# A change to a kernel

A Trainium2 kernel in raw Bass. Each change is traced through the code before it is run; then its result is given, and at the end why.

## The inputs

From the reference program:

~~~python
D_MODEL = 1024
BATCH = 1
SEQ = 512
DEPTH = 1
HEAD_DIM = 64
H_NSA = 4
H_DIL = 6
H_SB = 6
DIL_PAIRS = ((128, 1), (512, 4), (2048, 16))
N_DIL_GROUPS = len(DIL_PAIRS)
H_PER_DIL = H_DIL // N_DIL_GROUPS
CMP_LEN = 32
CMP_STRIDE = 16
CMP_HIDDEN = 128
SEL_BLOCK = 64
SEL_TOPK = 16
WIN_NSA = 512
Q_BLOCK = 128
D_FF = 4 * D_MODEL
N_SOFTMAX_HEADS = H_NSA + H_DIL
RMS_EPS = 1e-6
NEG_INF = -1e30
FORCE_BONUS = 1e4
NSA_Q_W = H_NSA * HEAD_DIM
NSA_KV_W = 6 * HEAD_DIM
NSA_GATE_W = 3 * H_NSA
DIL_W = 3 * H_DIL * HEAD_DIM
SB_W = 3 * H_SB * HEAD_DIM
D_PROJ = NSA_Q_W + NSA_KV_W + NSA_GATE_W + DIL_W + SB_W
PROJ_SPLITS = (NSA_Q_W, NSA_Q_W + NSA_KV_W, NSA_Q_W + NSA_KV_W + NSA_GATE_W,
               NSA_Q_W + NSA_KV_W + NSA_GATE_W + DIL_W)
D_CAT = (H_NSA + H_PER_DIL + H_SB) * HEAD_DIM
DEPTH_2 = 2
CHUNK = 64
N_MIXERS = 2
RWKV_HEAD = 64
RWKV_HEADS = D_MODEL // RWKV_HEAD
DECAY_LORA = 64
AAA_LORA = 64
MV_LORA = 32
GATE_LORA = 160
GN_EPS = 64e-5
CONV_WIDTH = 31
def setup_inputs(seed=0):
    out = dict(first_inputs(seed))
    for name, value in second_inputs(seed + 1).items():
        if name != "x":
            out[name + "_2"] = value
    return out
def setup_inputs(seed=0):
    import zlib
    import numpy as np
    out = dict(_drawn_inputs(seed))
    spreads = {}
    factors = {'norm_mix': 3.493,
     'qk_gain_nsa': 8.0,
     'qk_gain_dil': 8.0,
     'cmp_pe': 2.995,
     'mem_norm_g_2': 8.0,
     'norm_xattn_g_2': 8.0,
     'rwkv_w1_2': 3.434,
     'rwkv_w2_2': 3.43,
     'rwkv_ln_g_2': 3.316,
     'rwkv_ln_b_2': 8.0,
     'conv_b_in_2': 7.59,
     'conv_dw_b_2': 4.285,
     'conv_ln_g_2': 2.875,
     'conv_ln_b_2': 8.0,
     'conv_b_out_2': 5.16}
    for name, (base, spread) in spreads.items():
        noise = np.random.default_rng([zlib.crc32(name.encode()), seed]).standard_normal(out[name].shape)
        drawn = base * np.exp(spread * noise) if base else spread * noise
        out[name] = jnp.asarray(drawn.astype(out[name].dtype))
    for name, factor in factors.items():
        out[name] = (out[name] * factor).astype(out[name].dtype)
    return out
~~~

## The kernel

This version passes the check below. Parts that the changes do not touch are left out, as marked.

~~~python
from contextlib import ExitStack
import numpy as np
import concourse.bass as bass
from concourse import mybir
F32 = mybir.dt.float32
F32R = mybir.dt.float32r
ACT = mybir.ActivationFunctionType
ALU = mybir.AluOpType
AX = mybir.AxisListType
P = 128
T = 512
D = 1024
KD = D // P
HD = 64
NB = T // P
# ... lines 16 to 43 left out
WIDE = 66
# ... lines 45 to 81 left out
        self.chunk = 0
        self.first = self.limit = 0
# ... lines 84 to 122 left out
class Start:
# ... lines 124 to 139 left out
    def sync(self, sp):
        k = self.k
        for m in range(KD):
            sp.dma_start(k.x[:, m, :], self.a["x"][:, m, :]).then_inc(self.landed[m].sem, 16)
            if m % 2:
                n = m // 2
                sp.dma_start(k.raw[:, n, :], k.wall[k.first + n]).then_inc(self.slots[n].sem, 16)
    def tensor(self, pe):
        pe.wait_ge(self.made.sem, self.made(2 + len(self.EPS)))
    def scalar(self, act):
# ... lines 150 to 154 left out
        for m in range(KD):
            act.wait_ge(self.landed[m].sem, self.landed[m](16))
            act.activation(self.hs.hi[:, m, :], k.x[:, m, :], ACT.Copy, scale=k.vec("norm_mix", m)).then_inc(hi.sem, 1)
# ... lines 158 to 160 left out
            if m in (1, 3):
                n = m // 2
                act.wait_ge(self.slots[n].sem, self.slots[n](16))
                act.activation(k.w.hi[:, n, :], k.raw[:, n, :], ACT.Copy).then_inc(self.hi.sem, 1)
# ... lines 165 to 187 left out
    def gpsimd(self, g):
        k = self.k
        sq, ac, hi, lo = self.marks
        for m in range(KD):
# ... lines 192 to 194 left out
            else:
                g.wait_ge(ac.sem, ac(m))
                g.tensor_tensor(k.squares[:, :], k.squares[:, :], self.sq[:, m % 2, :], ALU.add).then_inc(ac.sem, 1)
# ... lines 198 to 203 left out
    k.first, k.limit = k.chunk, k.chunk + n_chunks
# ... lines 205 to 223 left out
class Linear:
# ... lines 225 to 228 left out
        self.width, self.feed, self.norm, self.bank, self.ready, self.unroll = width, feed, norm, bank, ready, unroll
# ... lines 230 to 239 left out
        self.chunk, self.c0 = k.chunk, k.chunk - k.first
# ... lines 241 to 274 left out
    def tensor(self, pe):
# ... lines 276 to 279 left out
        def sums(out, n, q, c, first, last):
# ... lines 281 to 336 left out
    def packed_tile(self, pe, m, out):
        kt, src, width = self.kt, self.src, self.width
        used, lo_r = self.marks[0], self.marks[3]
        for q in range(kt):
            n, place = divmod(m * kt + q, 8)
# ... lines 342 to 354 left out
    def split_hi(self, e, i, n):
# ... lines 356 to 360 left out
        e.activation(self.w.hi[:, s, :], self.raw[:, s, :], ACT.Copy).then_inc(hi_r.sem, 1)
# ... lines 362 to 367 left out
        used, through = self.marks[0], (m + 1) * self.kt
# ... lines 369 to 436 left out
def run(k, *stages):
    with k.nc.Block() as block:
        @block.sync
        def _(sp):
# ... lines 441 to 443 left out
        def _(pe):
# ... lines 445 to 447 left out
        def _(act):
# ... lines 449 to 451 left out
        def _(g):
# ... lines 453 to 455 left out
        def _(v):
# ... lines 457 to 464 left out
def copy_out(k, out, scale=1.0, width=T):
    used, free = k.marks("chunk_used", "bank_free")
    def act(e, i, j):
        e.wait_ge(used.sem, used(i * 4 + (j + 1)))
        e.activation(dyn(out, i * 4 + j)[:, 0:width], k.ps[:, j, 0:width], ACT.Copy, scale=scale).then_inc(free.sem, 1)
    return act
class ClosingTile:
# ... lines 472 to 474 left out
        self.k, self.last = k, last
# ... lines 476 to 479 left out
    def side(self, pe, h, after):
        k, last, m = self.k, self.last, KD - 1
# ... lines 482 to 484 left out
        for q in range(kt):
            n, place = divmod(m * kt + q, 8)
# ... lines 487 to 499 left out
    def sums(self, pe, h):
# ... lines 501 to 512 left out
    def tile(self, pe):
        k, last = self.k, self.last
        pe.wait_ge(last.evicted.sem, last.evicted(KD - 4 + RING))
        self.side(pe, 0, {})
        pe.wait_ge(last.added.sem, last.added(KD - 1))
        for b in range(4):
            pe.matmul(k.ps[:, 4 + b, 0:1], k.squares[:, b * P:(b + 1) * P], k.ones[:, 0:1], start=True, stop=False)
        pe.wait_ge(last.evicted.sem, last.evicted(KD - 1 + RING))
# ... lines 521 to 523 left out
    def squares(self, act):
        k, (product, added, squared, summed, root, inverse, spread) = self.k, self.closing
        act.wait_ge(self.last.added.sem, self.last.added(KD - 2))
        for h in range(2):
            act.wait_ge(added.sem, added(h + 1))
            act.activation(self.last.squared[:, 1, self.SIDES[h]], k.x[:, KD - 1, self.SIDES[h]], ACT.Square).then_inc(squared.sem, 1)
# ... lines 530 to 532 left out
    def evict(self, v, h):
# ... lines 534 to 536 left out
        else:
            used = self.last.marks[0]
            v.wait_ge(used.sem, used(KD * self.last.kt // 8))
        x = self.k.x[:, KD - 1, self.SIDES[h]]
        v.tensor_tensor(x, x, self.k.ps[:, 3 - h, self.SIDES[h]], ALU.add).then_inc(added.sem, 1)
# ... lines 542 to 554 left out
def residual(k, kt, src, tmp, per=1, bias=None, squares=True, gain=None, feed=None, early=None, bank=0, ready=None, prev=None,
# ... lines 556 to 582 left out
    def act(e, i, j):
# ... lines 584 to 594 left out
        e.activation(ahead.hi[:, m, :], k.x[:, m, :], ACT.Copy, scale=k.vec(gain, m)).then_inc(hi_r.sem, 1)
        e.activation(sqt[:, m % 2, :], k.x[:, m, :], ACT.Square).then_inc(sq.sem, 1)
    def pool(e, i, j):
# ... lines 598 to 603 left out
        else:
            e.wait_ge(ac.sem, ac(m))
            e.tensor_tensor(k.squares[:, :], k.squares[:, :], sqt[:, m % 2, :], ALU.add).then_inc(ac.sem, 1)
# ... lines 607 to 616 left out
class Projection:
# ... lines 618 to 633 left out
        for names, count in ((("gate_w_loaded",), 32), (("normed", "gate_sums"), KD), (("gates_made", "gates_masked"), 1),
                             (("transposed", "transposed_out"), 3),
                             (("z_ready", "softplus_log", "softplus_raw", "softplus_ready", "log_weights", "weights_raw",
                               "weights_ready"), n), (("softplus_steps",), 2 * n), (("sb_out", "sb_out_taken", "sb_out_hi"), self.H)):
            k.advance(count, *names)
    def linear(self, hs, ready):
        return Linear(self.k, N_PROJ, KD, hs, act=self.in_scalar, vector=self.in_vector, pool=self.in_pool,
                      fill=self.in_tensor, unroll=True, norm=True, ready=ready)
    def wait(self, e, name, n):
        e.wait_ge(self.s[name].sem, self.s[name](n))
    def done(self, ins, name, n=1):
        ins.then_inc(self.s[name].sem, n)
# ... lines 646 to 653 left out
        h, part = self.step(t)
# ... lines 655 to 673 left out
        h, part = self.step(t)
# ... lines 675 to 698 left out
        h, part = self.step(t)
# ... lines 700 to 704 left out
        h, part = self.step(4 * i + j)
# ... lines 706 to 746 left out
    def place(self, u):
        return 4 * (u // 4) + self.order(u // 4).index(u)
# ... lines 749 to 766 left out
    def accumulate(self, pe, u):
        k, (h, kb) = self.k, self.sticks[u]
        self.wait(pe, "softplus_ready", u + 1)
        mm = pe.matmul(k.ps[:, self.bank(u), 0:T - kb * P], k.negtri, self.cut(self.sp, u, T - kb * P), start=False,
                       stop=(kb == 3), skip_group_check=True)
        for later in range(kb + 1, 4):
            mm = pe.matmul(k.ps[:, self.bank(u), (later - kb) * P:T - kb * P], k.negones[:, :],
                           self.cut(self.sp, 4 * h + 3 - later, T - later * P), start=False, stop=(later == 3),
                           skip_group_check=True)
        self.done(mm, "log_weights")
    def values(self, pe, h):
        o = 64 * (h % 2)
        self.wait(pe, "weights_ready", 4 * h + 4)
        for kb in range(4):
            mm = pe.matmul(self.k.ps[o:o + 64, 4, kb * P:T], self.vt[:, kb, 4 + h // 2, o:o + 64],
                           self.cut(self.at, 4 * h + 3 - kb, T - kb * P), start=(kb == 0), stop=(kb == 3),
                           skip_group_check=True)
        self.done(mm, "sb_out")
    def absolutes(self, act, h):
        for u in self.order(h):
            w = T - self.sticks[u][1] * P
            self.wait(act, "z_ready", self.place(u) + 1)
# ... lines 789 to 792 left out
        for u in self.order(h):
            t = self.cut(self.sp, u, T - self.sticks[u][1] * P)
            self.wait(act, "softplus_steps", 4 * h + self.place(u) + 1)
# ... lines 796 to 833 left out
def prepare_mixers(k, a, pr, vt, far, kc, vc):
# ... lines 835 to 842 left out
    placed, w2_ld = k.sig("positions_loaded", "last_loaded")
    with k.tile("hn_sq", [P, 4, T], F32) as sq, k.tile("hn_rt", [P, 2, T], F32) as rt, \
# ... lines 845 to 849 left out
        def _(sp):
            c = CST["fan"]
            sp.dma_start(pos[:, :], a["cmp_pe"]).then_inc(placed.sem, 16)
# ... lines 853 to 857 left out
        def _(pe):
# ... lines 859 to 908 left out
        def _(act):
# ... lines 910 to 924 left out
            act.activation(hid_t[:, :, 0:N_CMP], k.ps[:, 3, 0:128].rearrange("p (c n) -> p c n", c=2)[:, :, 0:N_CMP],
                           ACT.Copy).then_inc(hc.sem, 1)
# ... lines 927 to 932 left out
        def _(v):
            v.wait_ge(placed.sem, placed(16))
            kv = pr[:, T_CMP, :].rearrange("p (n j) -> p j n", j=16)
            for half in range(2):
                v.tensor_tensor(raw[:, 16 * half:16 * half + 16, :], kv[:, :, half:half + N_CMP],
                                pos[:, 16 * half:16 * half + 16].unsqueeze(2).to_broadcast([P, 16, N_CMP]),
                                ALU.add).then_inc(raw_r.sem, 1)
# ... lines 940 to 959 left out
def softmax_mixers(k, pr, vt, gates, dist, dist_cmp, kc, vc, cat):
# ... lines 961 to 969 left out
    U = len(units)
# ... lines 971 to 973 left out
    part = Linear(k, KD, 3, Halves(cat.hi[:, 3:6, :], cat.lo[:, 3:6, :]), packed=True, unroll=True)
    added = part.marks[1]
    with k.tile("sm_p", [P, U - 4, T - P], F32) as p_even, k.tile("sm_pc", [P, 2, 4, 32], F32) as p_cmp, \
         k.tile("sm_st", [P, 2, 6, 32], F32) as st, nc.Block() as block:
        pt = vt[:, :, 4:7, :]
        NM, L, W, E, NMM, EL = range(6)
# ... lines 980 to 993 left out
        def _(sp):
            part.sync(sp)
        @block.tensor
        def _(pe):
# ... lines 998 to 1001 left out
            def scores(qb, u):
                g = qb * U + u
                qt, half, key = units[u][:3]
# ... lines 1005 to 1061 left out
        def _(v):
# ... lines 1063 to 1099 left out
            def taken(qb, n):
                m = 2 * qb + n
                part.wait_summed(v, m)
                v.tensor_tensor(k.x[:, m, :], k.x[:, m, :], k.ps[:, between(qb, n) % 4, :], ALU.add).then_inc(added.sem, 1)
            def sums(qb, i):
# ... lines 1105 to 1136 left out
        def _(act):
# ... lines 1138 to 1154 left out
            for qb in range(NB):
                for u in range(U):
# ... lines 1157 to 1162 left out
                    act.activation(pt[0:r, 0:nblk, g % 3, :], k.ps[0:r, 4 + g % 2, 0:nblk * P].rearrange(
                        "p (b t) -> p b t", b=nblk), ACT.Copy).then_inc(pt_r.sem, 1)
# ... lines 1165 to 1176 left out
        def _(gp):
# ... lines 1178 to 1195 left out
def first_block(k, a):
    nc = k.nc
    with ExitStack() as outer:
# ... lines 1199 to 1226 left out
        with nc.Block() as block:
            @block.vector
            def _(v):
# ... lines 1230 to 1238 left out
def mlp(k, room, hid, tmp, ready, early):
    half = F1 // P // 2
# ... lines 1241 to 1259 left out
        stages.append(Linear(k, half, KD, k.ahead, act=act, vector=vector, norm=(n == 0), bank=4, prev=KD,
                             ready=ready if n == 0 else None))
# ... lines 1262 to 1264 left out
        stages.append(residual(k, half, hid, tmp, per=2, squares=(n == 1), ready=made, prev=half, early=early if n else None))
    return stages
class Feed:
    def __init__(self, rec, i, whole, before=None):
        self.k, self.rec, self.i, self.whole, self.before = rec.k, rec, i, whole, before
# ... lines 1270 to 1273 left out
    def base(self, act, m):
# ... lines 1275 to 1279 left out
        act.activation(self.whole[:, m % self.n, :], rec.h[:, m, :], ACT.Copy, scale=rec.keep(self.i, m)).then_inc(based.sem, 1)
# ... lines 1281 to 1286 left out
    def rounded(self, act, m):
# ... lines 1288 to 1291 left out
        act.activation(self.rec.xs.hi[:, m, :], self.whole[:, m % self.n, :], ACT.Copy).then_inc(hi.sem, 1)
# ... lines 1293 to 1297 left out
class MixInputs:
# ... lines 1299 to 1345 left out
    def vector(self, v):
# ... lines 1347 to 1361 left out
        for m in range(KD):
# ... lines 1363 to 1365 left out
            for n, i in enumerate((1, 4, 5)):
# ... lines 1367 to 1369 left out
                rec.done(v.scalar_tensor_tensor(out, rec.h[:, m, 0:T - 1], k.vec("mu", 8 * i + m), out, ALU.mult, ALU.add),
# ... lines 1371 to 1375 left out
class Recurrence:
    C = 8
    L = 64
    ORDER = (0, 4, 1, 5, 2, 6, 3, 7)
    def __init__(self, k, a, low):
# ... lines 1381 to 1383 left out
        self.h, self.vv = at(64).tile("h", KD, T), at(64).tile("vv", KD, T)
        self.RA, self.decay = at(80).tile("RA", 2, KD, T), at(80).tile("decay", KD, NB, P)
        self.K, self.first = at(112).tile("K", KD, T), at(112).tile("xm_first", KD, T)
# ... lines 1387 to 1397 left out
        self.E, self.Em, self.t0 = s.tile("E", 2, self.C, self.L + 1), s.tile("Em", 2, self.C, self.L + 1), at(172).tile("t0", T)
        s = at(151)
        self.outer, self.Ta = s.tile("outer", 2, 256), s.tile("Ta", 8, 32)
        self.bonus = s.tile("bonus_rows", T)
# ... lines 1402 to 1404 left out
        self.U, self.AX, self.PM = late.tile("U", 8, 64), late.tile("AX", 2, NB, P), late.tile("PM", 8, 320)
        self.KT, self.VT, self.GX = late.tile("KT", NB, P), late.tile("VT", NB, P), late.tile("GX", 2, NB, P)
        self.W, self.Q, self.S = late.tile("W", NB, 2, 64), late.tile("Q", NB, 2, 64), late.tile("S", self.C, 64)
        self.wide = late.tile("spread_late", D)
        self.turned = (self.q1, self.q2), (late.tile("blocks4", 32, 32), late.tile("blocks5", 32, 32))
        assert late.at <= low + 64 * 1024
        self.m = {n: k.marks(n) for n in (
            "lora_loaded", "lora_based", "lora_mixed", "mix_used", "lora_inner", "h_made", "constant_made",
            "heads_summed", "kk_root", "kk_inverse", "rate_sums", "rates", "rate_gains",
# ... lines 1414 to 1420 stand in the diff
        k.advance(3, "zeroed")
    def wait(self, e, name, n):
        e.wait_ge(self.m[name].sem, self.m[name](n))
    def done(self, ins, name, n=1):
        ins.then_inc(self.m[name].sem, n)
    def half(self, hh):
        return slice(64 * hh, 64 * hh + 64)
    def chunk(self, i):
        return slice(i * P, (i + 1) * P)
    def keep(self, i, m):
        return self.keeps[:, 8 * i + m:8 * i + m + 1]
    def load(self, e):
        for dst, src in ((self.lora_a[:, :, :], self.a["lora_a"]), (self.wb[:, :, :], self.a["lora_b"][:, 0:2, :]),
                         (self.spread[0:WIDE, :], self.a["consts"][0:WIDE, CST["spread"]:CST["spread"] + D])):
            self.done(e.dma_start(dst, src), "lora_loaded", 16)
    def build(self):
        k = self.k
        used, self.free = k.marks("chunk_used", "bank_free")
        self.feed_k = Feed(self, 2, self.first)
# ... lines 1440 to 1452 left out
    def sync(self, sp):
        sp.wait_ge(self.v_used.sem, self.v_used(KD))
        self.done(sp.dma_start(self.wide[0:WIDE, :], self.a["consts"][0:WIDE, CST["spread"]:CST["spread"] + D]),
# ... lines 1456 to 1474 left out
    def heads_sum(self, pe, m):
        pe.wait_ge(self.k_free.sem, self.k_free(m + 1 + RING))
        self.done(pe.matmul(self.k.ps[0:WIDE, 7, :], self.k.own(m), self.sq[:, m % 2, :], start=(m == 0),
                            stop=(m == KD - 1)), "heads_summed")
    def keys_tensor(self, pe, t):
        k, wait, done = self.k, self.wait, self.done
# ... lines 1481 to 1495 left out
        k, wait, done = self.k, self.wait, self.done
# ... lines 1497 to 1562 left out
        k, wait, done = self.k, self.wait, self.done
# ... lines 1564 to 1571 left out
        k, wait, done = self.k, self.wait, self.done
# ... lines 1573 to 1583 left out
        wait, done = self.wait, self.done
# ... lines 1585 to 1588 left out
        wait, done = self.wait, self.done
# ... lines 1590 to 1604 left out
        k, wait, done = self.k, self.wait, self.done
# ... lines 1606 to 1642 left out
        k, wait = self.k, self.wait
# ... lines 1644 to 1653 left out
    def gather(self, act, p):
# ... lines 1655 to 1661 left out
        for g in range(4):
            s = slice(32 * g, 32 * g + 32)
            self.done(act.activation(blocks[s, :, at].rearrange("p t u -> p u t"),
                                     k.ps[s, 4:6, :].rearrange("p b (u t) -> p (b u) t", u=4)[:, :, s], ACT.Copy),
                      "gathered")
    def values_scalar(self, act, i, j):
        k, wait, done = self.k, self.wait, self.done
# ... lines 1669 to 1675 left out
        act.activation(self.vv[:, t, :], k.ps[:, j, :], ACT.Copy).then_inc(self.v_free.sem, 1)
        for p in ((1,), (3,), (4,), (6,), (), (), (), ())[t]:
            if p == 4:
                wait(act, "bonus_sums", KD)
                done(act.activation(self.bonus[0:WIDE, :], k.ps[0:WIDE, 7, :], ACT.Copy), "bonus_kept")
            self.gather(act, p)
    def solve_steps(self, v, batch):
        wait, done = self.wait, self.done
# ... lines 1684 to 1694 left out
        for s in range(31):
# ... lines 1696 to 1701 left out
            done(v.tensor_tensor(x[:, s + 1:32, 0:cols], x[:, s + 1:32, 0:cols], tmp, ALU.add), "solve")
# ... lines 1703 to 1707 left out
        turned, straight = self.turned[batch]
        done(v.transpose(turned[:, :, :], x[:, :, :]), "solve")
        done(v.transpose(straight[:, :, :], x[:, :, :].rearrange("p t s -> p s t")), "solve")
        yield
    def place(self, g, p):
        wait, done = self.wait, self.done
# ... lines 1714 to 1719 stand in the diff
            s, o = slice(32 * b, 32 * b + 32), 32 * (b % 2)
            done(g.tensor_copy(self.Tt[s, :, o:o + 32], turned[s, :, at].rearrange("p t u -> p u t")), "placed")
        for b in (0, 2):
            s = slice(32 * b, 32 * b + 32)
            done(g.tensor_copy(self.Ta[s, :, :], straight[s, :, at].rearrange("p t u -> p u t")), "placed")
    def tokens_tensor(self, pe, p, first, last):
        k, wait, done = self.k, self.wait, self.done
        if first:
            pass
        elif p == 0:
            wait(pe, "gathered", 4 * KD)
            wait(pe, "bonus_kept", 1)
# ... lines 1732 to 1740 stand in the diff
            for i in range(NB):
                mm = pe.transpose(k.ps[:, 3 + n, self.chunk(i)], src[:, self.chunk(i)], k.ident)
            done(mm, "by_token")
    def tokens_scalar(self, act, p):
        k, wait, done = self.k, self.wait, self.done
        if p == 0:
# ... lines 1747 to 1749 left out
        for n in range(4):
            wait(act, "by_token", 4 * p + n + 1)
            sums = k.ps[:, 3 + n, :]
            if n == 0:
                out, sums = self.AX[:, :, :, 0:64], sums.rearrange("p (i h c) -> p h i c", i=NB, h=2)
            elif n == 1:
                out = self.PM[:, :, 0:64].rearrange("p (h i) c -> p h i c", h=2)
                sums = sums.rearrange("p (i h c) -> p h i c", i=NB, h=2)
            else:
                out, sums = (self.KT, self.VT)[n - 2][:, :, :], sums.rearrange("p (i t) -> p i t", i=NB)
            done(act.activation(out, sums, ACT.Copy), "by_token_taken")
    def product_bank(self, i, hh):
        return ((7, 0), (3, 4))[i // 2][hh]
    def products_tensor(self, pe, p, part):
        k, wait, done = self.k, self.wait, self.done
        if part == 0:
            if p:
                wait(pe, "solved_taken", 2 * p)
            wait(pe, "vec", 4 * p + 4)
        else:
            wait(pe, "by_token_taken", 4 * p + 2)
        for i in (2 * part, 2 * part + 1):
            for n, src in enumerate((self.rate, self.K)):
                for e, hh in ((0, 0), (1, 1), (1, 0), (0, 1)):
                    o, at = self.half(hh), slice(P * i + 64 * e, P * i + 64 * e + 64)
                    c = 256 * (i % 2) + 128 * n
                    mm = pe.matmul(k.ps[self.half(e), self.product_bank(i, hh), c:c + P], src[o, p, at],
                                   self.RA[o, :, p, at], start=True, stop=True)
        done(mm, "products")
    def masks_vector(self, v, p, part):
        k, wait, done = self.k, self.wait, self.done
        wait(v, "products", 2 * p + part + 1)
        for hh in range(2):
# ... lines 1783 to 1807 stand in the diff
        for q in range(8):
            for e in range(2):
                o = self.half(e)
                mm = pe.matmul(k.ps[o, 6, 256 + 32 * q:256 + 32 * q + 32], self.U[o, q, :], self.Tt[o, q, 32:64], start=True,
                               stop=True)
# ... lines 1813 to 1820 stand in the diff
                for e in range(2):
                    o = self.half(e)
                    mm = pe.matmul(k.ps[o, (7, 0)[part], c:c + P], self.Tt[o, NB * hh + i, :], self.AX[o, hh, i, :], start=True,
                                   stop=True)
        done(mm, "solved")
    def moves_tensor(self, pe, p, part):
        k, wait, done = self.k, self.wait, self.done
        wait(pe, "solved_taken", 2 * p + part + 1)
        for i in (2 * part, 2 * part + 1):
            for e, hh in ((0, 0), (1, 1), (1, 0), (0, 1)):
                o = self.half(e)
                mm = pe.matmul(k.ps[self.half(hh), 3 + e, self.chunk(i)], self.GX[o, hh, i, 0:64], self.PM[o, NB * hh + i, 0:P],
                               start=True, stop=True)
        if part:
            done(mm, "moves")
    def seeds_tensor(self, pe, p):
        k, wait = self.k, self.wait
        if p:
            wait(pe, "y_taken", p)
        for i in range(NB):
            for e, hh in ((0, 0), (1, 1), (1, 0), (0, 1)):
                if (i, e) != (NB - 1, 1):
                    o, h = self.half(e), self.half(hh)
                    pe.matmul(k.ps[h, 1 + e, 64 * i:64 * i + 64], self.KT[o, i, h], self.VT[o, i, h], start=(i == 0), stop=False,
                              skip_group_check=True)
        for i in range(NB):
            for e, hh in ((0, 0), (1, 1), (1, 0), (0, 1)):
                o, h = self.half(e), self.half(hh)
                pe.matmul(k.ps[h, 1 + e, 256 + 64 * i:256 + 64 * i + 64], self.VT[o, i, h], self.PM[o, NB * hh + i, 192:256],
                          start=False, stop=False, skip_group_check=True)
    def solved_seeds_tensor(self, pe, p):
        k, wait, done = self.k, self.wait, self.done
        for i in range(NB):
# ... lines 1854 to 1861 stand in the diff
                mm = pe.matmul(k.ps[h, 1 + e, 256 + 64 * i:256 + 64 * i + 64], self.GX[o, hh, i, 64:P],
                               self.PM[o, NB * hh + i, 64:P], start=False, stop=False, skip_group_check=True)
        done(mm, "state_seed")
# ... lines 1865 to 1871 stand in the diff
            mm = pe.matmul(k.ps[o, 1 + e, 64 * i:64 * i + 64], self.W[o, i, e, :], self.S[o, c, :], start=False, stop=True,
                           skip_group_check=True)
# ... lines 1874 to 1880 stand in the diff
                o = self.half(hh)
                mm = pe.matmul(k.ps[o, 1 + e, 256 + 64 * i:256 + 64 * i + 64], self.S[o, c, :], self.Q[o, i, e, :], start=False,
                               stop=True, skip_group_check=True)
        if last == self.C:
            done(mm, "y_sums")
    def state_vector(self, v, p, c):
        k, wait, done = self.k, self.wait, self.done
        i, e = c // 2, c % 2
        if c:
            wait(v, "state_sums", 6 * p + c)
        else:
            wait(v, "state_seed", p + 1)
        done(v.tensor_scalar(self.S[:, c + 1, :], k.ps[:, 1 + e, 64 * i:64 * i + 64], self.sm[:, p, c:c + 1], None, ALU.mult),
             "state_made")
    def moves_vector(self, v, p):
        k, wait, done = self.k, self.wait, self.done
        wait(v, "moves", p + 1)
# ... lines 1898 to 1906 stand in the diff
        wait(act, "zeroed", 3)
        sums = k.ps[:, 6, 0:256].rearrange("p (u t) -> p u t", u=8)
        for r in (32, 96):
            done(act.activation(self.U[r:r + 32, :, 0:32], sums[r:r + 32, :, :], ACT.Copy), "u32_taken")
    def ak_v_scalar(self, act, p):
        k, wait, done = self.k, self.wait, self.done
        wait(act, "ak_v", p + 1)
        done(act.activation(self.AX[:, :, :, 64:P], k.ps[:, 5, :].rearrange("p (h i t) -> p h i t", h=2, i=NB), ACT.Copy),
             "ak_v_taken")
    def t32_scalar(self, act, p):
        k, wait, done = self.k, self.wait, self.done
        wait(act, "t32", p + 1)
        sums = k.ps[:, 6, 256:512].rearrange("p (u t) -> p u t", u=8)
        for r in (0, 64):
            done(act.activation(self.Tt[r:r + 32, :, 32:64], sums[r:r + 32, :, :], ACT.Copy), "t32_taken")
    def solved_scalar(self, act, p):
        k, wait, done = self.k, self.wait, self.done
        for part in range(2):
            wait(act, "solved", 2 * p + part + 1)
            done(act.activation(self.GX[:, :, 2 * part:2 * part + 2, :],
                                k.ps[:, (7, 0)[part], :].rearrange("p (h i t) -> p h i t", h=2, i=2), ACT.Copy), "solved_taken")
    def y_scalar(self, act, p):
        k, wait, done = self.k, self.wait, self.done
        wait(act, "y_sums", p + 1)
        done(act.activation(self.RA[:, 0, p, :].rearrange("p (i e t) -> p e i t", i=NB, e=2),
# ... lines 1932 to 1972 stand in the diff
                    self.moves_tensor(pe, p, part)
                self.solved_seeds_tensor(pe, p)
    def scalar(self, act):
# ... lines 1976 to 1988 stand in the diff
        self.wait(g, "key_normed", KD)
        for t in (self.Tt, self.Ta):
            self.done(g.memset(t[:, :, :], 0.0), "zeroed")
        self.wait(g, "zeroed", 2)
        self.place(g, 0)
# ... lines 1994 to 2001 stand in the diff
        for _ in self.solve_steps(v, 0):
# ... lines 2003 to 2027 stand in the diff
        self.k, self.a, self.z, self.mem, self.sqm, self.ms = k, a, z, mem, sq, ms
        self.y, self.bonus, self.inner = recurrence.RA[:, 0], recurrence.vv, recurrence.inner_g
        self.wb, self.picks = room.tile("gwb", 2, D), room.tile("gpick", -(-(N_CONST - CST["pick"]) // 8) * 8)
        self.sqt, self.rtt = room.tile("gsq", 2, T), room.tile("grt", 2, T)
        self.marks = k.marks("gn_mean", "gn_centred", "gn_squared", "gn_summed", "gn_root", "gn_inverse", "gn_spread",
                             "lora_out", "gn_scaled", "gn_shifted", "gn_done", "z_hi", "z_lo")
# ... lines 2034 to 2045 left out
    def sync(self, sp):
# ... lines 2047 to 2051 left out
        for n in range(2):
            sp.dma_start(k.raw[:, n, :], k.wall[k.first + n]).then_inc(self.slots[n].sem, 16)
        sp.dma_start(self.wb[:, :, :], a["lora_b"][:, 2:4, :]).then_inc(ld.sem, 16)
        for n in range(2, k.lead):
            if n >= RING:
                sp.wait_ge(lo_r.sem, lo_r(n - RING + 1))
            sp.dma_start(k.raw[:, n % RING, :], k.wall[k.first + n]).then_inc(self.slots[n % RING].sem, 16)
# ... lines 2059 to 2065 left out
    def tensor(self, pe):
        k, y, rows = self.k, self.y, WIDE
# ... lines 2068 to 2103 left out
    def scalar(self, act):
# ... lines 2105 to 2114 left out
        def split(n):
            act.wait_ge(self.slots[n].sem, self.slots[n].base + 16)
            act.activation(k.w.hi[:, n, :], k.raw[:, n, :], ACT.Copy).then_inc(hi_r.sem, 1)
# ... lines 2118 to 2132 left out
        for m in range(KD):
            act.wait_ge(normed.sem, normed(m + 1))
            act.activation(self.ms.hi[:, m, :], self.mem[:, m, :], ACT.Copy).then_inc(hi.sem, 1)
    def rounded(self, act, m):
        nd, zh = self.marks[10], self.marks[11]
        act.wait_ge(nd.sem, nd(m + 1))
        act.activation(self.z.hi[:, m, :], self.y[:, m, :], ACT.Copy).then_inc(zh.sem, 1)
    def gpsimd(self, g):
        k, squared = self.k, self.memory[0]
        hi_r, lo_r = self.splits
        for n in range(1, KD):
# ... lines 2144 to 2146 left out
            g.tensor_tensor(self.sqm[:, 0, :], self.sqm[:, 0, :], self.sqm[:, n, :], ALU.add).then_inc(self.added.sem, 1)
# ... lines 2148 to 2150 left out
    def vector(self, v):
# ... lines 2152 to 2154 left out
        for m in range(KD):
            v.wait_ge(me.sem, me(m + 1))
            v.scalar_tensor_tensor(y[:, m, :], k.ps[:, m % 2, :], -1.0 / 64, y[:, m, :], ALU.mult, ALU.add).then_inc(ce.sem, 1)
# ... lines 2158 to 2193 left out
class MemoryKeys:
# ... lines 2195 to 2198 left out
    def taken(self, act, bank, m):
        act.wait_ge(self.used.sem, self.used(m + 1))
        out = self.km[:, m, :] if m < KD else self.raw[:, m - KD, :]
        act.activation(out, self.k.ps[:, bank + m % 4, 0:MEM], ACT.Copy).then_inc(self.free.sem, 1)
    def turn(self, pe, t):
        k = self.k
        if t == 0:
            pe.wait_ge(self.free.sem, self.free(2 * KD + RING))
            for n in range(4):
                mb, half = n % 2, n // 2
# ... lines 2209 to 2218 left out
class Attention:
    U = 16
# ... lines 2221 to 2241 left out
        return Linear(k, KD, KD, k.ahead, vector=vector, act=act, fill=self.tensor_step, norm=True, bank=4, unroll=True,
                      ready=ready, prev=KD)
# ... lines 2244 to 2302 left out
    def scalar_step(self, act, t):
# ... lines 2304 to 2312 left out
        if n is not None:
# ... lines 2314 to 2317 left out
            act.activation(self.pt[:, h % 2, :, qb * P:(qb + 2) * P].rearrange("p m (u t) -> p u m t", u=2),
                           k.ps[:, 2, :].rearrange("p (u m t) -> p u m t", u=2, m=2), ACT.Copy).then_inc(te.sem, 1)
        n = self.result(t)
        if n is not None:
            act.wait_ge(po.sem, po(n + 1))
            act.activation(self.out.hi[:, n, :], k.ps[:, self.out_bank(n), :], ACT.Copy).then_inc(oh.sem, 1)
# ... lines 2324 to 2336 left out
class Conformer:
# ... lines 2338 to 2371 left out
    def inputs_vector(self, v, i, j):
# ... lines 2373 to 2380 left out
        v.scalar_tensor_tensor(u[:, f, TAPS - 1:], k.ps[:, 4 + j - 1, :], k.vec("cb_in", f), sg[:, f % 2, :],
                               ALU.add, ALU.mult).then_inc(self.free.sem, 2)
# ... lines 2383 to 2410 left out
    def inputs_scalar(self, act, i, j):
# ... lines 2412 to 2422 left out
        for t in range(PE_TAPS):
            act.activation(self.diag[:, f % 4, t, :], k.ident, ACT.Copy, scale=self.tap(f, t)).then_inc(self.dg.sem, 1)
# ... lines 2425 to 2433 left out
        mm = pe.matmul(self.k.ps[:, 0, :], self.k.ones[:, :], self.y[:, m, :], start=(m == 0), stop=(m == KD - 1))
# ... lines 2435 to 2439 left out
        mm = pe.matmul(self.k.ps[:, 1, :], self.k.ones[:, :], self.sq[:, m, :], start=(m == 0), stop=(m == KD - 1))
# ... lines 2441 to 2449 left out
    def memory_vector(self, v, i, j):
# ... lines 2451 to 2456 left out
        for m in range(KD):
            v.scalar_tensor_tensor(y[:, m, :], k.ps[:, 0, :], -1.0 / D, y[:, m, :], ALU.mult, ALU.add).then_inc(ce.sem, 1)
# ... lines 2459 to 2472 left out
    def memory_scalar(self, act, i, j):
# ... lines 2474 to 2485 left out
        if m == 15:
            for n in range(KD):
# ... lines 2488 to 2490 left out
                act.activation(self.out.hi[:, n, :], y[:, n, :], ACT.Copy).then_inc(hi.sem, 1)
def conv_ffn(k, layer, at, tmp, ready, gain=None, closing=False):
# ... lines 2493 to 2499 left out
    before = 0
    for part, FT in enumerate(FFN_PARTS):
        used, free, ub_r, cv, silu, hi, lo = k.marks("chunk_used", "bank_free", "ffn_copied", "ffn_conv", "ffn_silu",
                                                     "hidden_hi", "hidden_lo")
        def act(e, i, j, free=free, cv=cv, silu=silu, hi=hi):
            f = 2 * i + j // 2
            if j % 2:
# ... lines 2507 to 2509 left out
                e.activation(a_.hi[:, f, :], tm[:, f % 2, :], ACT.Copy).then_inc(hi.sem, 1)
# ... lines 2511 to 2596 left out
    k.lead, k.first, k.limit = RING + AHEAD, k.chunk, k.n_chunks
# ... lines 2598 to 2644 left out
    k.ps = nc.alloc_psum_tensor("ps", [P, 8, 512], F32)
# ... lines 2646 to 2655 left out
def chunks(w):
    K, M = w.shape
# ... lines 2658 to 2661 left out
def stream(w):
    K, M = w.shape
    tiles = w.reshape(K // P, P, M // P, P).transpose(2, 0, 1, 3).reshape(-1, 8, P, P)
    return np.ascontiguousarray(tiles.transpose(0, 2, 1, 3)).reshape(-1, P, 1024)
def interleave(w, pairs):
    K = w.shape[0]
# ... lines 2668 to 2756 left out
~~~

## The check

Each version is built for the chip and then run in the instruction-level simulator with its race detector on. The run must end, and the outputs must be finite and agree with the reference within bounds. A version can fail by a data race, a semaphore race, a deadlock, NaN or inf, wrong values, a read of memory that it has not written, or a refusal by the build. The simulator fills memory that was never written with NaN and refuses most reads of bytes that still belong to an earlier tile. The race detector takes semaphore waits and drains, with what follows from them, as order. Queue order serves between TensorE's matmuls and transposes, except in the row-tile case below; on another engine it does not order a compute instruction's write after an earlier compute instruction's read, whatever the distance. It also counts as data races, when nothing orders them, two engines on one PSUM bank and 32-partition quadrant, reads included; two matmuls from different row tiles of one tiling mode into one bank and quadrant; and two Pool instructions in which different Q7 cores both read or both write the same 16 partitions, the cores being counted from each operand's start partition. A wait on an engine's compute instruction covers its earlier compute instructions. Most reads of SBUF or PSUM bytes last written under another tensor's name are refused, padding included.

## Change 1, to the kernel above

~~~diff
--- before.py
+++ after.py
@@ -1414,7 +1414,7 @@
             "decay_sums", "decays", "key_gained", "bonus_in", "bonus_sums", "bonus_kept", "spread_sums", "bonus_out",
             "cumulated", "grown", "spread", "key_normed", "vec", "small", "early_products", "gathered", "zeroed", "solve",
             "placed", "by_token", "by_token_taken", "products", "masked", "ak_v", "ak_v_taken", "u32", "u32_taken",
-            "t32", "t32_taken", "solved", "solved_taken", "moves", "moves_taken", "state_seed", "state_sums", "state_made",
+            "t32", "t32_taken", "solved", "solved_taken", "moves", "moves_taken", "out_kept", "out_made", "state_seed", "state_sums", "state_made",
             "y_sums", "y_taken", "spread_loaded")}
         k.advance(48, "lora_loaded")
         k.advance(KD, "spread")
@@ -1714,6 +1714,8 @@
         wait(g, "solve", 67 * (p // 4) + 67)
         if p:
             wait(g, "solved", 2 * p)
+        if p >= 2:
+            wait(g, "out_made", p - 1)
         turned, straight = self.turned[p // 4]
         at = slice(8 * (p % 4), 8 * (p % 4) + 8)
         for b in range(4):
@@ -1732,9 +1734,10 @@
             pe.wait_ge(self.v_free.sem, self.v_free(KD + RING))
             wait(pe, "vec", 4 * KD)
         else:
-            wait(pe, "moves_taken", 4 * p)
+            wait(pe, "moves_taken", 2 * p)
+            wait(pe, "out_kept", p)
         if first == 2 and p:
-            wait(pe, "bonus_out", p)
+            wait(pe, "ak_v_taken", p)
             wait(pe, "t32_taken", 2 * p)
         for n in range(first, last):
             src = (self.RA[:, 1, p, :], self.rate[:, p, :], self.K[:, p, :], self.vv[:, p, :])[n]
@@ -1783,25 +1786,32 @@
             q = NB * hh + 2 * part
             done(v.tensor_tensor(self.PM[:, q:q + 2, 64:320], k.ps[:, self.product_bank(2 * part, hh), :].rearrange("p (u t) -> p u t", u=2),
                                  k.cst("m4", 512).rearrange("p (u t) -> p u t", u=2), ALU.mult), "masked")
-    def u32_tensor(self, pe, p):
+    def u32_tensor(self, pe, p, part):
         k, wait, done = self.k, self.wait, self.done
-        wait(pe, "placed", 6 * p + 6)
-        wait(pe, "zeroed", 3)
-        wait(pe, "masked", 4 * p + 4)
-        wait(pe, "by_token_taken", 4 * p + 4)
-        for q in range(8):
-            for e in range(2):
-                o = self.half(e)
-                mm = pe.matmul(k.ps[o, 6, 32 * q:32 * q + 32], self.PM[o, q, 128:192], self.Ta[o, q, :], start=True, stop=True)
-        done(mm, "u32")
-    def ak_v_tensor(self, pe, p):
+        if part == 0:
+            wait(pe, "placed", 6 * p + 6)
+            wait(pe, "zeroed", 3)
+            wait(pe, "by_token_taken", 4 * p + 4)
+        wait(pe, "masked", 4 * p + 2 * part + 2)
+        for hh in range(2):
+            for i in (2 * part, 2 * part + 1):
+                q = NB * hh + i
+                for e in range(2):
+                    o = self.half(e)
+                    mm = pe.matmul(k.ps[o, 6, 32 * q:32 * q + 32], self.PM[o, q, 128:192], self.Ta[o, q, :], start=True, stop=True)
+        if part:
+            done(mm, "u32")
+    def ak_v_tensor(self, pe, p, part):
         k, wait, done = self.k, self.wait, self.done
-        for q in range(8):
-            for e in range(2):
-                o = self.half(e)
-                mm = pe.matmul(k.ps[o, 5, 64 * q:64 * q + 64], self.PM[o, q, 256:320], self.VT[o, q % NB, self.half(q // NB)],
-                               start=True, stop=True)
-        done(mm, "ak_v")
+        for hh in range(2):
+            for i in (2 * part, 2 * part + 1):
+                q = NB * hh + i
+                for e in range(2):
+                    o = self.half(e)
+                    mm = pe.matmul(k.ps[o, 5, 64 * q:64 * q + 64], self.PM[o, q, 256:320], self.VT[o, i, self.half(hh)],
+                                   start=True, stop=True)
+        if part:
+            done(mm, "ak_v")
     def t32_tensor(self, pe, p):
         k, wait, done = self.k, self.wait, self.done
         wait(pe, "u32_taken", 2 * p + 2)
@@ -1813,8 +1823,11 @@
         done(mm, "t32")
     def solved_tensor(self, pe, p, part):
         k, wait, done = self.k, self.wait, self.done
-        wait(pe, "t32_taken", 2 * p + 2)
-        wait(pe, "ak_v_taken", p + 1)
+        if part == 0:
+            wait(pe, "t32_taken", 2 * p + 2)
+            wait(pe, "ak_v_taken", p + 1)
+        else:
+            wait(pe, "bonus_out", p + 1)
         for hh in range(2):
             for i in (2 * part, 2 * part + 1):
                 c = P * (2 * hh + i % 2)
@@ -1854,8 +1867,8 @@
             for e, hh in ((0, 0), (1, 1), (1, 0), (0, 1)):
                 if (i, e) != (NB - 1, 1):
                     o, h = self.half(e), self.half(hh)
-                    pe.matmul(k.ps[h, 1 + e, 64 * i:64 * i + 64], self.PM[o, NB * hh + i, 0:64], self.GX[o, hh, i, 64:P],
-                              start=False, stop=False, skip_group_check=True)
+                    mm = pe.matmul(k.ps[h, 1 + e, 64 * i:64 * i + 64], self.PM[o, NB * hh + i, 0:64], self.GX[o, hh, i, 64:P],
+                                   start=False, stop=False, skip_group_check=True)
         for i in range(NB):
             for e, hh in ((0, 0), (1, 1), (1, 0), (0, 1)):
                 o, h = self.half(e), self.half(hh)
@@ -1865,7 +1878,7 @@
     def state_tensor(self, pe, p, c):
         k, wait, done = self.k, self.wait, self.done
         i, e = c // 2, c % 2
-        wait(pe, "moves_taken", 4 * p + 4)
+        wait(pe, "moves_taken", 2 * p + 2)
         wait(pe, "state_made", 7 * p + c)
         for hh in range(2):
             o = self.half(hh)
@@ -1874,7 +1887,9 @@
         done(mm, "state_sums")
     def y_tensor(self, pe, p, first, last):
         k, wait, done = self.k, self.wait, self.done
-        wait(pe, "state_made", 7 * p + 7)
+        if first == 1:
+            wait(pe, "out_made", p + 1)
+        wait(pe, "state_made", 7 * p + last - 1)
         for c in range(first, last):
             i, e = c // 2, c % 2
             for hh in range(2):
@@ -1898,9 +1913,18 @@
         eye = k.cst("eye", 64).unsqueeze(1).to_broadcast([P, NB, 64])
         for e in range(2):
             sums = k.ps[:, 3 + e, :].rearrange("p (i t) -> p i t", i=NB)
-            r = self.RA[:, 0, p, :].rearrange("p (i e t) -> p i e t", i=NB, e=2)[:, :, e, :]
             done(v.tensor_tensor(self.W[:, :, e, :], sums[:, :, 0:64], eye, ALU.add), "moves_taken")
-            done(v.tensor_tensor(self.Q[:, :, e, :], sums[:, :, 64:P], r, ALU.add), "moves_taken")
+    def output_scalar(self, act, p):
+        k, wait, done = self.k, self.wait, self.done
+        wait(act, "moves_taken", 2 * p + 2)
+        done(act.activation(self.Q[:, :, :, :].rearrange("p i e t -> p e i t"),
+                            k.ps[:, 3:5, :].rearrange("p e (i t) -> p e i t", i=NB)[:, :, :, 64:P], ACT.Copy), "out_kept")
+    def output_pool(self, g, p):
+        wait, done = self.wait, self.done
+        wait(g, "out_kept", p + 1)
+        wait(g, "placed", 6 * min(p + 2, KD))
+        q = self.Q[:, :, :, :].rearrange("p i e t -> p (i e t)")
+        done(g.tensor_tensor(q, q, self.RA[:, 0, p, :], ALU.add), "out_made")
     def u32_scalar(self, act, p):
         k, wait, done = self.k, self.wait, self.done
         wait(act, "u32", p + 1)
@@ -1932,41 +1956,51 @@
                             k.ps[:, 1:3, 256:512].rearrange("p e (i t) -> p e i t", i=NB), ACT.Copy), "y_taken")
     def spread_late(self, pe, p):
         k, wait, done = self.k, self.wait, self.done
-        wait(pe, "ak_v_taken", p + 1)
+        wait(pe, "masked", 4 * p + 2)
         wait(pe, "bonus_kept", 1)
         wait(pe, "spread_loaded", 16)
-        done(pe.matmul(k.ps[:, 5, :], self.wide[0:WIDE, self.chunk(p)], self.bonus[0:WIDE, :], start=True, stop=True),
+        done(pe.matmul(k.ps[:, 0, :], self.wide[0:WIDE, self.chunk(p)], self.bonus[0:WIDE, :], start=True, stop=True),
              "spread_sums")
     def bonus_vector(self, v, p):
         self.wait(v, "spread_sums", p + 1)
-        self.done(v.tensor_tensor(self.vv[:, p, :], self.vv[:, p, :], self.k.ps[:, 5, :], ALU.mult), "bonus_out")
+        self.done(v.tensor_tensor(self.vv[:, p, :], self.vv[:, p, :], self.k.ps[:, 0, :], ALU.mult), "bonus_out")
     def tensor(self, pe):
-        self.tokens_tensor(pe, 0, 0, 2)
-        self.tokens_tensor(pe, 0, 2, 4)
-        for part in range(2):
-            self.products_tensor(pe, 0, part)
         for p in range(KD + 1):
+            more, old = p < KD, p - 1
+            if more:
+                self.tokens_tensor(pe, p, 0, 2)
             if p:
-                if p < KD:
-                    self.tokens_tensor(pe, p, 0, 2)
-                self.state_tensor(pe, p - 1, 1)
-                if p < KD:
-                    self.tokens_tensor(pe, p, 2, 4)
-                self.state_tensor(pe, p - 1, 2)
-                if p < KD:
-                    self.products_tensor(pe, p, 0)
-                self.state_tensor(pe, p - 1, 3)
-                if p < KD:
-                    self.products_tensor(pe, p, 1)
-                for c in range(4, 7):
-                    self.state_tensor(pe, p - 1, c)
-                self.y_tensor(pe, p - 1, 1, self.C)
-            if p < KD:
-                self.u32_tensor(pe, p)
-                self.ak_v_tensor(pe, p)
+                self.state_tensor(pe, old, 1)
+            if more:
+                self.tokens_tensor(pe, p, 2, 4)
+            if p:
+                self.state_tensor(pe, old, 2)
+            if more:
+                self.products_tensor(pe, p, 0)
+            if p:
+                self.state_tensor(pe, old, 3)
+            if more:
+                self.products_tensor(pe, p, 1)
+            if p:
+                self.state_tensor(pe, old, 4)
+            if more:
+                self.u32_tensor(pe, p, 0)
+            if p:
+                self.state_tensor(pe, old, 5)
+            if more:
+                self.ak_v_tensor(pe, p, 0)
+            if p:
+                self.state_tensor(pe, old, 6)
+                self.y_tensor(pe, old, 1, 7)
+            if more:
+                self.u32_tensor(pe, p, 1)
+                self.ak_v_tensor(pe, p, 1)
+            if p:
+                self.y_tensor(pe, old, 7, self.C)
+            if more:
+                self.spread_late(pe, p)
                 self.t32_tensor(pe, p)
                 self.seeds_tensor(pe, p)
-                self.spread_late(pe, p)
                 for part in range(2):
                     self.solved_tensor(pe, p, part)
                 for part in range(2):
@@ -1976,13 +2010,14 @@
         for p in range(KD + 1):
             if p < KD:
                 self.tokens_scalar(act, p)
+                self.u32_scalar(act, p)
+                self.ak_v_scalar(act, p)
             if p:
                 self.y_scalar(act, p - 1)
             if p < KD:
-                self.u32_scalar(act, p)
-                self.ak_v_scalar(act, p)
                 self.t32_scalar(act, p)
                 self.solved_scalar(act, p)
+                self.output_scalar(act, p)
     def gpsimd(self, g):
         fed = self.feed_v.handed
         g.wait_ge(fed.sem, fed(KD))
@@ -1994,8 +2029,10 @@
         g.wait_ge(self.v_used.sem, self.v_used(KD))
         self.wait(g, "placed", 6)
         self.done(g.memset(self.U[:, :, :], 0.0), "zeroed")
-        for p in range(1, KD):
-            self.place(g, p)
+        for p in range(KD):
+            if p + 1 < KD:
+                self.place(g, p + 1)
+            self.output_pool(g, p)
     def vector(self, v):
         self.wait(v, "small", KD)
         self.wait(v, "vec", 4 * KD)
@@ -2003,25 +2040,29 @@
             pass
         steps = self.solve_steps(v, 1)
         v.wait_ge(self.v_used.sem, self.v_used(KD))
-        def some(p, count):
-            for _ in range(count if p <= 3 else 0):
+        def some(p, first, later):
+            for _ in range((first, later, later, later, 0, 0, 0, 0)[p]):
                 next(steps, None)
-        for part in range(2):
-            self.masks_vector(v, 0, part)
         for p in range(KD + 1):
+            more, old = p < KD, p - 1
             if p:
-                for c in range(3):
-                    self.state_vector(v, p - 1, c)
-                if p < KD:
-                    self.masks_vector(v, p, 0)
-                self.state_vector(v, p - 1, 3)
-                if p < KD:
-                    self.masks_vector(v, p, 1)
-                for c in range(4, 7):
-                    self.state_vector(v, p - 1, c)
-            if p < KD:
-                some(p, 9)
+                self.state_vector(v, old, 0)
+                self.state_vector(v, old, 1)
+                self.state_vector(v, old, 2)
+                self.state_vector(v, old, 3)
+            if more:
+                self.masks_vector(v, p, 0)
+            if p:
+                self.state_vector(v, old, 4)
+            if more:
+                self.masks_vector(v, p, 1)
+            if p:
+                self.state_vector(v, old, 5)
+                self.state_vector(v, old, 6)
+            if more:
+                some(p, 9, 4)
                 self.bonus_vector(v, p)
+                some(p, 4, 4)
                 self.moves_vector(v, p)
 class GroupNorm:
     def __init__(self, k, a, recurrence, z, mem, sq, ms, room):
~~~

### Trace

1. Hunks.
- New marks "out_kept", "out_made".
- `place` waits "out_made" p−1.
- `tokens_tensor` waits "moves_taken" 2p, "out_kept" p; "ak_v_taken" p replaces "bonus_out" p.
- `u32_tensor` (bank 6) and `ak_v_tensor` (bank 5) split in parts; `u32_tensor` waits "masked" 4p+2·part+2.
- `solved_tensor` part 1 (bank 0) waits "bonus_out" p+1.
- `solved_seeds_tensor`: `mm =` only.
- `state_tensor` waits "moves_taken" 2p+2; `y_tensor` waits "out_made", "state_made" 7p+last−1.
- Q leaves `moves_vector`: ScalarE copies banks 3:5 into Q, Pool adds `RA[:,0,p]`.
- `spread_late`/`bonus_vector` move from bank 5 to bank 0.
- TensorE, ScalarE, Pool and VectorE loops reordered; `some` gets new counts.

2. Counts per p: "moves_taken" 2, "masked" 4, "placed" 6, "state_made" 7, "by_token_taken" 4. Mask part 0 covers q = 0,1 and 4,5, which equals `NB*hh+i` for i = 0,1, so the "masked" 4p+2 wait fits. `y_tensor(…,1,7)` reads S[1..6] and waits 7p+6; the c=7 call waits 7p+7. Both agree.

3. Solve steps. New total 13+8+8+8 = 37; old total 4·9 = 36. "solve" is 67 per batch: 31·2 + 2 transposes + 3 earlier. The old 36 sufficed before `place(4)`. Is 37 in time? `place(4)` is issued on Pool in trip 3, before `output_pool(3)`. VectorE's last `some(3,4,4)` follows `bonus_vector(3)`, which needs `spread_late(3)`. TensorE reaches that after `y_tensor(2,…)`, needing "out_made" 3. `output_pool(2)` precedes `place(4)`, so the chain holds no cycle.

4. Cycle search, trip p=1.
TensorE: tokens(0,2), state(0,1), tokens(2,4), state 2, products 0, state 3, products 1, state 4, u32 0, state 5, ak_v 0, state 6, y(1..6), u32 1, ak_v 1, y(7), spread.
VectorE: sv0..sv3, mask 0, sv4, mask 1, sv5, sv6.
state c needs "state_made" c (sv c−1), and sv c needs "state_sums" c. State 4 needs sv3, issued before mask 0. u32 0 needs mask 0, which needs products 0. State 5 needs sv4; state 6 needs sv5, behind mask 1, which needs products 1, already issued. ScalarE: tokens, u32 (needs u32 part 1), ak_v, `y_scalar` (needs y(7), which needs only sv6). `t32_tensor` needs "u32_taken"; seeds need "y_taken". `place(1)` needs "solved" 2, reached with "placed" 6 and "bonus_out" 1. No wait here depends on a later instruction of its own chain.

5. Bank 0. Sequence per p: products (i=0,1, hh=1), mask 0, spread, `bonus_vector`, solved part 1, `solved_scalar`. Spread waits "masked" 4p+2; solved part 1 waits "bonus_out" p+1; products(p+1,0) waits "solved_taken" 2p+2. Row tiles: products write bank 0 from rows 64–127, spread from rows 0–65, separated by the "masked" chain. Bank 7: solved part 0 follows u32 part 1's "masked" 4p+4. Both banks are ordered.

6. Banks 3 and 4. moves(p) follow the same "masked" 4p+4. `output_scalar` waits "moves_taken" 2p+2, so VectorE's and ScalarE's reads do not overlap. Tokens(p+1) waits both "moves_taken" and "out_kept". Products part 1 waits "by_token_taken" 4p+2. These close.

7. Bank 5. Tokens n=2 waits "ak_v_taken" p; ak_v part 0 follows "by_token_taken" 4p+4 in u32 part 0. `vv[:,p]` is overwritten by `bonus_vector(p)` after "spread_sums", which follows the transpose on TensorE. Bank 6: tokens n=3 waits "t32_taken" 2p; `t32_tensor` waits "u32_taken"; `u32_scalar` starts only after part 1. Each e uses rows and partitions `half(e)`, so the two row tiles hit different quadrants of banks 5 and 6.

8. Q. Written by `output_scalar(p)`, read by y(p−1) and rewritten by Pool. `output_scalar(p)` ← "moves_taken" ← "moves"(p), later on TensorE than y(p−1), which waited "out_made" p. Pool's read of `RA[:,0,p]` precedes `y_scalar(p)`'s write through "out_made" → y → "y_sums". Layout (i e t) matches the removed view of RA. Operands are legal: Pool touches SBUF only, ScalarE has three free dims. Q comes from `late`, first written after "moves", no earlier than the old VectorE write.

9. Pool neighbours. `place(p+1)` copies start at partitions 32b, so cores counted from the start differ from `output_pool`'s. Order: place(1), out(0), place(2), out(1), place(3). out(p) waits "placed" 6(p+2), capped at 48 for p=6,7. place(p+1) waits "out_made" p. Buffers are different, and both directions are waited.

10. ScalarE order against PM, AX, KT, VT. `tokens_scalar(p)` writes after "by_token". TensorE readers of p−1 (moves, solved_seeds) precede tokens(p) in queue. Masks write PM[64:320] after "products". `ak_v_scalar` writes AX[64:] after solved(p−1). Unchanged in substance. S: sv0 of p−1 writes S[1] after "state_seed", which follows y(p−2).

11. Banks 1 and 2, TensorE against VectorE. `state_tensor(c)` writes bank 1+c%2; `state_vector(c)` reads it. State c waits sv(c−1), which covers sv(c−2), the last reader of that bank. `y_tensor` previously waited "state_made" 7p+7, after every read. Now y(old,1,7) waits 7p+6, meaning sv5 complete. It writes `k.ps[o, 1 + e, 256 + 64*i …]` for c = 1..6: banks 2,1,2,1,2,1, both halves. sv6 has c=6, i=3, e=0 and reads `k.ps[:, 1, 192:256]`, waiting only "state_sums" 6p+6, raised by state 6, the instruction just before y(old,1,7). Is anything ordering sv6 against the y matmuls of c = 2, 4, 6 into bank 1? Their other wait is "out_made" p+1, raised from "out_kept" and "moves_taken", VectorE work preceding sv0. sv6's increment (7p+7) is waited only by y(old,7,8), later. sv6 does not wait "y_sums". So at loop trip 1 (old=0), VectorE reads bank 1 columns 192:256 on all quadrants while TensorE writes bank 1 columns 320:512 with no order. The Trainium skill, "PSUM — Partial Sum Buffer", states that different addresses in one bank and quadrant still collide. This recurs for old = 0..7.

12. Remaining: y(old,7,8) writes bank 2 after 7p+7, covering sv5. `y_scalar` waits "y_sums", after that. Accumulation flags: no `start=True` lands in banks 1 and 2 between seeds and y. The `advance` calls printed do not cover these marks.

13. Weighing. No deadlock or build refusal was found, and values are logically consistent. The unordered pair in step 11 lacks a wait on every schedule and is met in loop trip 1. The forecast is a PSUM bank conflict on bank 1 between `state_vector(…, 6)` and `y_tensor(…, 1, 7)`.

Verdict before the run: it fails with a data race (chance of passing: 4 in 100).

### Result

The version failed with a data race.

~~~text
PsumBankConflict: PSUM bank conflict (core 0): DVE READ(ps) and the earlier PE WRITE(ps) both use PSUM bank 1, partitions 0-31, and nothing orders them: the earlier instruction is PE instruction #3944 and engine DVE is only synchronized with PE instructions through #3933.
Prior Instruction I-6611 :  PE Matmult out=[dt.float32@ps_set+960:[[4096, 64], [1, 64]]] in=[dt.float32@Q_79_3675_set+384:[[512, 64], [1, 64]], dt.float32@S_80_3676_set+384:[[512, 64], [1, 64]]] start_tensor_calc=False stop_tensor_calc=True tile_size=(64, 64) tile_position=(0, 0) 
Current Instruction I-10448 : DVE TensorScalarPtr wait:S[state_sums]>=6 out=[dt.float32@S_80_3676_set+448:[[512, 128], [1, 64]]] in=[dt.float32@ps_set+704:[[4096, 128], [1, 64]], dt.float32@sm_50_3646_set+6:[[64, 128], [1, 1]]] op0=AluOpType.mult reverse0=False op1=AluOpType.bypass reverse1=False apply_transpose=False is_tensor_scalar_addr=False is_scalar_tensor_tensor=False is_tensor_tensor_scan=False negate_second_output=False  update:S[state_made]++1
  F
~~~

## Trying a fix

Step 11 found this fault: bank 1, partitions 0-31, is read by `state_vector(v, 0, 6)` (`state_sums` >= 6) and written by a `y_tensor(pe, 0, 1, 7)` matmul, PE #3944. DVE is synchronized only through #3933. The wait 7p+6 omits that read; 7p+7 includes it.

~~~diff
--- before.py
+++ after.py
@@ -1890,5 +1890,5 @@
         if first == 1:
             wait(pe, "out_made", p + 1)
-        wait(pe, "state_made", 7 * p + last - 1)
+        wait(pe, "state_made", 7 * p + 7)
         for c in range(first, last):
             i, e = c // 2, c % 2
~~~

All y matmuls now follow the seventh state read, in either bank. `state_vector(…, 6)` needs only `state_tensor(…, 6)`, issued before y, and mask part 1, whose products are already issued, so no cycle forms. The split u32 and ak_v parts and the Q and bonus moves stay. The remaining risk is a second fault hidden in the reordered Pool, ScalarE or bank 0 work, none of which shows an open order. Chance of passing: 87 in 100.

The patched version passed the check.

The run confirms that raising the `y_tensor` wait to 7p+7 cures the fault in the simulator (not run on a chip). The c=1, 3, 5 matmuls write bank 2, whose last state read 7p+6 already covered, so their overlap with the c=6 read is given up. Issuing those three first and holding only c=2, 4, 6 was another place; no run tested it. The rest of the change stays.

## Why change 1 failed

The rule comes from the Trainium skill, "PSUM — Partial Sum Buffer": two engines on one bank and quadrant at once collide even at disjoint columns. Before the change, `wait(pe, "state_made", 7 * p + 7)` held every y matmul behind the last state read, whose own increment it counts. A chip would be harmed whenever the accesses overlap: that page reports status 1004 and wrong data for colliding reads.

The trace in hindsight. Step 11 decided it: it set the wait value against the last state read and named the y matmuls left unordered. Step 3 split the 67 partly on left-out lines of `solve_steps`, but its comparison of 37 steps with the 36 that sufficed in the passing kernel does not need that split; step 12 noted only that the printed `advance` calls do not cover the marks. The patched version keeps the `some` counts and both new marks, which settles those doubts for the simulator. Step 2's "Both agree" held for S only, as step 11 then showed.

To carry over. When a change lowers a TensorE wait to what the matmul's SBUF inputs need, check which VectorE or ScalarE reads or writes of the output's PSUM bank and quadrant the old value also covered, at any columns.
